# A change to a kernel

A Trainium2 kernel in raw Bass. Each change is traced through the code before it is run; then its result is given, and at the end why.

## The inputs

From the reference program:

~~~python
D_MODEL = 1024
BATCH = 1
SEQ = 1024
DEPTH = 1
DEC_BATCH = 8
DEC_SEQ = 16
PAST_LEN = 256
CHUNK = 64
HGRN_BLOCK = CHUNK // 4
A_HEADS = 4
A_DK = 128
A_DV = 128
A_WIDTH = A_HEADS * A_DV
B_WIDTH = D_MODEL // 2
CONV_W = 3
D_FF = 2816
N_IN = 4 * A_WIDTH + 3 * B_WIDTH
EPS = 1e-6
kernel_name = 'hybrid_hgrn2_shortconv_convffn_stream_step'
_drawn_inputs = setup_inputs
def setup_inputs(seed: int = 0) -> dict:
    key = jax.random.key(seed)
    ks = jax.random.split(key, 32)
    D = D_MODEL
    def nrm(k, shape, scale):
        return jax.random.normal(k, shape, jnp.float32) * scale
    return {
        'x_prompt': nrm(ks[0], (BATCH, SEQ, D), 1.0),
        'x_sample': nrm(ks[1], (DEC_BATCH, DEC_SEQ, D), 1.0),
        'state_hgrn': nrm(ks[2], (DEPTH, DEC_BATCH, A_HEADS, A_DK, A_DV), 0.5),
        'state_conv': nrm(ks[3], (DEPTH, DEC_BATCH, CONV_W - 1, B_WIDTH), 1.0),
        'state_ffn_conv': nrm(ks[4], (DEPTH, DEC_BATCH, CONV_W - 1, D_FF), 1.0),
        'c_prompt': nrm(ks[5], (BATCH, D), 1.0),
        'c_sample': nrm(ks[6], (DEC_BATCH, D), 1.0),
        'w_ada': nrm(ks[7], (DEPTH, D, 6 * D), 0.5 * D ** -0.5),
        'b_ada': nrm(ks[8], (DEPTH, 6 * D), 0.02),
        'g_pre_mix': 1.0 + nrm(ks[9], (DEPTH, D), 0.05),
        'g_post_mix': 1.0 + nrm(ks[10], (DEPTH, D), 0.05),
        'g_pre_ffn': 1.0 + nrm(ks[11], (DEPTH, D), 0.05),
        'g_post_ffn': 1.0 + nrm(ks[12], (DEPTH, D), 0.05),
        'w_in': nrm(ks[13], (DEPTH, D, N_IN), D ** -0.5),
        'hgrn_lb_logits': nrm(ks[14], (DEPTH, A_WIDTH), 1.0),
        'hgrn_norm': 1.0 + nrm(ks[15], (DEPTH, A_DV), 0.05),
        'w_pa': nrm(ks[16], (DEPTH, A_WIDTH, D), A_WIDTH ** -0.5),
        'conv_w': nrm(ks[17], (DEPTH, CONV_W, B_WIDTH), CONV_W ** -0.5),
        'w_pb': nrm(ks[18], (DEPTH, B_WIDTH, D), B_WIDTH ** -0.5),
        'w_bgate': nrm(ks[19], (DEPTH, D, 2 * D), D ** -0.5),
        'w_o': nrm(ks[20], (DEPTH, D, D), D ** -0.5),
        'w_up': nrm(ks[21], (DEPTH, D, 2 * D_FF), D ** -0.5),
        'ffn_conv_w': nrm(ks[22], (DEPTH, CONV_W, D_FF), CONV_W ** -0.5),
        'w_down': nrm(ks[23], (DEPTH, D_FF, D), D_FF ** -0.5),
    }
def setup_inputs(seed=0):
    import zlib
    import numpy as np
    out = dict(_drawn_inputs(seed))
    spreads = {}
    factors = {'state_hgrn': 8.0, 'g_post_mix': 3.64, 'g_post_ffn': 4.1, 'hgrn_norm': 5.395}
    for name, (base, spread) in spreads.items():
        noise = np.random.default_rng([zlib.crc32(name.encode()), seed]).standard_normal(out[name].shape)
        drawn = base * np.exp(spread * noise) if base else spread * noise
        out[name] = __import__('jax').numpy.asarray(drawn.astype(out[name].dtype))
    for name, factor in factors.items():
        out[name] = (out[name] * factor).astype(out[name].dtype)
    return out
~~~

## The kernel

This version passes the check below. Parts that the changes do not touch are left out, as marked.

~~~python
from contextlib import ExitStack
import concourse.bass as bass
from concourse import mybir
P = 128
F32 = mybir.dt.float32
F32R = mybir.dt.float32r
U32 = mybir.dt.uint32
ALU = mybir.AluOpType
ACT = mybir.ActivationFunctionType
NEG_HUGE = -3.0e38
LN_FLOOR = 2.0 ** -63
EPS = 1e-6
class Link:
    def __init__(self, eng, sem, base=0):
        self.eng, self.sem, self.base, self.n = eng, sem, base, 0
    def __call__(self, ins):
        self.n += 1
        ins.then_inc(self.sem, 1)
        self.eng.wait_ge(self.sem, self.base + self.n)
def build_trunk(nc, io):
    NP_, D = io["x_prompt"].shape[1:]
    NB, LS = io["x_sample"].shape[:2]
    DFF = io["w_down"].shape[1]
    AW = io["w_pa"].shape[1]
    BW = io["w_pb"].shape[1]
    H = AW // P
    T = NP_ + NB * LS
    KD = D // P
    KF = DFF // P
    KB = BW // P
    NT = T // P
    NPT = NP_ // P
    NG, G = 3, T // 3
    C = NB + 1
    HALF = D // 2
    assert NB * LS == P and G <= 512 and io["state_hgrn"].shape[0] == 1 and KF % 2 == 0
    assert NG * G == T and 2 * G <= NP_ < 3 * G and H == KB == 4 and H * P == 512
# ... lines 38 to 44 stand in the diff
    sems, kept, parts = {}, {}, [1]
    def sem(name):
        if name.startswith(("ws_", "late_")):
            if name not in kept:
                kept[name] = nc.alloc_semaphore(name)
            return kept[name]
        if name not in sems:
            sems[name] = nc.alloc_semaphore(f"{name}_part{parts[0]}")
        return sems[name]
# ... lines 54 to 58 left out
    def hold(sp, name, value):
        sp.wait_ge(sem(name), value)
        sp.sem_inc(sem("sp_passed"), 1)
    def sb(ctx, name, shape, dt=F32, side="left"):
        return ctx.enter_context(nc.sbuf_tensor(name, shape, dt, side=side))
    def pb(ctx, name, shape):
        return ctx.enter_context(nc.psum_tensor(name, shape, F32))
    def f32(ap):
        return ap.bitcast(F32)
    PASSES = ((0, 0), (0, 1), (1, 0))
    SLOTS = 2
    def give_slots(eng, names):
        for name in names:
            eng.sem_inc(sem(name), SLOTS)
# ... lines 73 to 76 left out
    def start_at_one(eng, names):
        for name in names:
            eng.sem_inc(sem(name), 1)
    class WeightStream:
# ... lines 81 to 85 left out
        def load(self, sp, u, s, src):
            k = src.shape[0] // P
            hold(sp, self.name + "_lo", u * 2 + (s + 1))
            sp.dma_start(self.raw[:, s, 0:k * P].rearrange("p (k m) -> p k m", m=P),
                         src.rearrange("(k p) m -> p k m", p=P)).then_inc(sem(f"{self.name}_in{s}"), 16)
        def split(self, pool, u, s, k):
            raw, hi, lo = self.raw[:, s, :k * P], self.halves[:, s, 0, :k * P], self.halves[:, s, 1, :k * P]
            pool.wait_ge(sem(f"{self.name}_in{s}"), u * 16 + 16)
            pool.wait_ge(sem(self.name + "_mm"), u * (2 * NG) + (s + 1) * NG)
            pool.tensor_tensor(hi, raw, ones[:, 0:1].to_broadcast([P, k * P]), ALU.mult).then_inc(sem(self.name + "_hi"), 1)
            pool.wait_ge(sem(self.name + "_hi"), u * 2 + (s + 1))
            pool.tensor_tensor(lo, raw, f32(hi), ALU.subtract).then_inc(sem(self.name + "_lo"), 1)
        def product(self, pe, u, s, k, moving, bank, between=None):
            pe.wait_ge(sem(self.name + "_lo"), u * 2 + (s + 3))
            for g in range(NG):
                out, free, value = bank(g)
                pe.wait_ge(sem(free), value)
                for j, (a, b) in enumerate(PASSES):
                    for kt in range(k):
                        last = pe.matmul(out[:, 0:G], self.halves[:, s, a, kt * P:(kt + 1) * P],
                                         moving[:, b, kt, g * G:(g + 1) * G],
                                         start=(j == 0 and kt == 0), stop=(j == 2 and kt == k - 1))
                    if j == 2:
                        last.then_inc(sem(self.name + "_mm"), 1)
                    if between is not None:
                        between(g * 3 + j)
        def arrived(self, eng, u, s, g=NG - 1):
            eng.wait_ge(sem(self.name + "_mm"), u * (2 * NG) + (s * NG + SLOTS * NG + g + 1))
    def groups(ps):
        return ps[:, :, 0:G]
    def by_group(ap):
        return ap.rearrange("p (g t) -> p g t", t=G)
    with top:
# ... lines 119 to 125 stand in the diff
        scale2 = sb(top, "scale2", [P, KD, C])
        shift2 = sb(top, "shift2", [P, KD, C])
        log_bounds = sb(top, "log_lower_bounds", [P, 2, H])
# ... lines 129 to 134 stand in the diff
        def two_slots(ps, name, u, s):
            return lambda g: (ps[s][:, g, :], f"{name}_pfree{s}", u + 1)
        def modulate(dve, name, u, s, pT, full, scale, shift, sample=False):
            t = u * 2 + s
            buf = full[:, s % full.shape[1], :].rearrange("p (k t) -> p k t", t=P)
            src = pT[:, s].rearrange("p a (k t) -> p (a k) t", t=P)
# ... lines 141 to 173 left out
        def transposes(pe, name, u, s, xn, pT):
            t = u * 2 + s
            pe.wait_ge(sem(name + "_xn"), t + 2)
            pe.wait_ge(sem(name + "_pT"), t + 1)
            for k in range(KD):
                last = pe.transpose(pT[:, s, k // 4, (k % 4) * P:(k % 4 + 1) * P], xn[:, s % xn.shape[1], k * P:(k + 1) * P],
                                    ident[:, :])
            last.then_inc(sem(name + "_xT"), 1)
        o_bada, o_fcw, o_gmix = 0, 6 * KD, 6 * KD + 3 * KF
        o_gffn = P
        o_cw = o_gffn + KD
# ... lines 185 to 240 stand in the diff
                    rows_in(1, o_lb - P, io["hgrn_lb_logits"].rearrange("a (k p) -> (a k) p", p=P))
                    rows_in(1, o_gpost - P, io["g_post_mix"].rearrange("a (k p) -> (a k) p", p=P))
# ... lines 243 to 245 left out
                    rows_in(0, o_gmix, io["g_pre_mix"].rearrange("a (k p) -> (a k) p", p=P))
                    fst = io["state_ffn_conv"].rearrange("a b w (k p) -> (a b w k) p", p=P)
# ... lines 248 to 269 stand in the diff
                    pool.affine_select(out=ident[:, :], in_=ident[:, :], compare_op=ALU.not_equal, fill=1.0,
# ... lines 271 to 289 stand in the diff
                        if following is not None:
                            act.wait_ge(sem("in_xn"), t + 1)
                            act.dma_start(xt[:, 1 - s], following).then_inc(sem(f"x_in{1 - s}"), 16)
                        act.wait_ge(sem(f"x_in{s}"), u * 16 + 16)
                        link = Link(act, sem("in_norm"), t * 3)
# ... lines 295 to 297 left out
                        act.wait_ge(sem("in_xT"), t + 1)
                        act.activation(xn[:, s], xt[:, s], ACT.Copy, scale=stat[:, s, 2:3]).then_inc(sem("in_xn"), 1)
                    with act.Fori(0, NPT // 2 - 1, 1) as i:
                        for s in range(2):
                            norm(i, s, xp_dram[bass.ds((i * 2 + s + 1) * P, P), :])
# ... lines 303 to 447 stand in the diff
                            u, s, hd = i * 3, n, i * 2 + n
                            ws.arrived(act, u, s)
                            act.activation(by_group(Q[:, hd, :]), groups(ps[s]), ACT.Silu).then_inc(sem(f"qfi_pfree{s}"), 1)
                        act.preload_act_table_set("natural_log_exp_and_others")
                        for n in range(2):
# ... lines 453 to 470 left out
                            act.dma_start(kfv_scratch[0, :, hd, :], kst[:, :]).then_inc(sem("k_out"), 16)
                            act.wait_ge(sem("f_done"), hd + 1)
                            act.dma_start(kfv_scratch[1, :, hd, :], lst[:, :]).then_inc(sem("f_out"), 16)
                        for n in range(2):
                            u, s, hd = i * 3 + 2, n, i * 2 + n
                            ws.arrived(act, u, s)
                            if hd:
                                act.wait_ge(sem("v_out"), 16 * hd)
# ... lines 479 to 503 stand in the diff
                        dve.wait_ge(sem("f_softplus"), hd + 1)
                        link(dve.scalar_tensor_tensor(step[0], z, 0.0, step[1], ALU.min, ALU.subtract))
                        if hd:
                            dve.wait_ge(sem("f_k"), hd)
                        dve.scalar_tensor_tensor(step[2], z, 0.0, step[1], ALU.max, ALU.add).then_inc(sem("f_kexp"), 1)
                        dve.wait_ge(sem("f_kexp"), hd + 1)
                        dve.sem_inc(sem(f"qfi_pfree{s}"), 1)
# ... lines 511 to 515 left out
                        dve.scalar_tensor_tensor(lst[:, :], ft[0][:, :], lb, ft[3][:, :], ALU.max, ALU.add) \
# ... lines 517 to 523 stand in the diff
        Kc = sb(rec, "k_chunk", [P, 2, HW])
# ... lines 525 to 535 left out
        S = sb(rec, "state", [P, HW])
        LEVELS = P.bit_length() - 1
        SLEVELS = LS.bit_length() - 1
# ... lines 539 to 586 left out
            act.wait_ge(sem(x + "ms"), c + 1)
# ... lines 588 to 647 left out
        def chunk_step(pe, x, u, s, tok, levels, step, inter, state_product):
# ... lines 649 to 660 left out
            elif step == "kd":
                pe.wait_ge(sem(x + "fin"), c * 2 + 2)
                pe.wait_ge(sem(x + "vt"), c + 1)
                for hd in range(H):
                    last = pe.transpose(head(pt, hd), head(Kd, hd), ident[:, :])
                last.then_inc(sem(x + "kdT"), 1)
            elif step == "o":
# ... lines 668 to 671 left out
                for hd in range(H):
                    pe.matmul(head(po, hd), head(vt, hd), head(A, hd), start=True, stop=x == "s_")
                    last = inter(hd)
# ... lines 675 to 681 left out
                pe.matmul(px[:, :], ones[:, :], Qb[:, :], start=True, stop=True).then_inc(sem(x + "ms"), 1)
            else:
# ... lines 684 to 687 left out
                for hd in range(H):
                    last = pe.matmul(pl[:, l % 2, hd * P // 2:(hd + 1) * P // 2], head(Kl[:, l % 2, :], hd),
                                     Ql[:, l % 2, hd * P // 2:(hd + 1) * P // 2], start=True, stop=True)
                last.then_inc(sem(x + "lev"), 1)
# ... lines 692 to 696 left out
        sctx = ExitStack()
        with sctx:
            S0 = [M[:, b // 2, b % 2 * HW:(b % 2 + 1) * HW] for b in range(NB)]
# ... lines 700 to 716 stand in the diff
                            .then_inc(sem("s_S0"), 16)
                    for n in (2, 3):
                        ws.load(sp, U0 + 1, n % 2, w_in[:, 3 * AW + n * P:3 * AW + (n + 1) * P])
                    sp.wait_ge(sem("gate_rows"), 1)
# ... lines 721 to 766 left out
                def _(dve):
                    def states():
# ... lines 769 to 783 left out
                                .then_inc(sem("s_new"), 1)
# ... lines 785 to 794 stand in the diff
                    dve.sem_inc(sem("gates_ready"), 1)
# ... lines 796 to 800 left out
                    dve.tensor_copy(gk[:, :, :], pgate[0:C * KD, 0:2 * P].rearrange("p (n t) -> p n t", n=2)) \
                        .then_inc(sem("gate_rows"), 1)
# ... lines 803 to 805 left out
                def _(pe):
                    def inter(hd):
                        if hd == 0:
                            pe.wait_ge(sem("s_S0"), 16 * NB)
                        for b in range(NB):
                            at = slice(hd * P + b * LS, hd * P + (b + 1) * LS)
                            last = pe.matmul(po[:, at], head(S0[b], hd), Qb[:, at], start=False,
                                             stop=(b == NB - 1), skip_group_check=True)
                        return last
                    def state_product(b):
                        pe.wait_ge(sem("s_kdm"), b + 1)
                        if b >= 2:
                            pe.wait_ge(sem("s_new"), b - 1)
# ... lines 819 to 837 stand in the diff
                            if callable(step):
# ... lines 839 to 842 left out
        ctx = ExitStack()
        with ctx:
            ring = pb(ctx, "p_ring", [P, 4, 512])
            U = sb(ctx, "conv_in", [P, 2 + NP_])
# ... lines 847 to 863 left out
            with nc.Block() as block:
# ... lines 865 to 886 left out
                def _(pool):
                    with pool.Fori(0, TURNS // 2, 1) as i:
                        for q in range(2, 8):
                            ws.split(pool, *slot(i, q), KD)
# ... lines 891 to 977 left out
                def _(pe):
                    FIRST = (0, 1, 2, 3, 5, 6, 7, 8, 9, 10, 11, 12)
# ... lines 980 to 1000 left out
        ctx = ExitStack()
# ... lines 1002 to 1024 left out
                def _(pool):
                    with pool.Fori(1, 2 * KD, 1) as j:
                        ws.split(pool, j + U0, 0, KD)
                        ws.split(pool, j + U0, 1, H)
                @block.tensor
                def _(pe):
                    for n, (_, _, u0) in enumerate(HALVES):
                        def turn(j):
                            local = j + n * KD
                            ws.product(pe, j + u0, 0, KD, h, two_slots(ps, "mix", local, 0))
                            if isinstance(j, int):
                                pe.wait_ge(sem("branch_lo"), (n + 1) * H)
                            ws.product(pe, j + u0, 1, H, branch, two_slots(ps, "mix", local, 1))
                        turn(0)
                        with pe.Fori(1, KD, 1) as j:
                            turn(j)
# ... lines 1041 to 1103 left out
        ctx = ExitStack()
# ... lines 1105 to 1274 left out
        ctx = ExitStack()
# ... lines 1276 to 1408 left out
                            .then_inc(sem("gate_rows"), 1)
                        act.activation(U[:, 2 + 2 * G:], gate[:, 2, 0:REST], ACT.Copy).then_inc(sem("gate_rows"), 1)
# ... lines 1411 to 1507 left out
    }
def kernel(**inputs):
# ... lines 1510 to 1516 stand in the diff
    for name, shape in outs.items():
        io[name] = nc.dram_tensor(name, tuple(shape), F32, kind="ExternalOutput").ap()
# ... lines 1519 to 1521 left out
~~~

## The check

Each version is built for the chip and then run in the instruction-level simulator with its race detector on. The run must end, and the outputs must be finite and agree with the reference within bounds. A version can fail by a data race, a semaphore race, a deadlock, NaN or inf, wrong values, a read of memory that it has not written, or a refusal by the build. The simulator fills memory that was never written with NaN and refuses most reads of bytes that still belong to an earlier tile.

## Change 1, to the kernel above

~~~diff
--- before.py
+++ after.py
@@ -38,7 +38,6 @@
     REST = NP_ - 2 * G
     w_in, w_bgate, w_up = io["w_in"][0], io["w_bgate"][0], io["w_up"][0]
     gate_scratch = nc.dram_tensor("gate_rows_scratch", (2, C, D), F32, kind="Internal").ap()
-    ada_scratch = nc.dram_tensor("ada_rows_scratch", (6, C, D), F32, kind="Internal").ap()
     kfv_scratch = nc.dram_tensor("k_logf_v_scratch", (3, P, H, T), F32, kind="Internal").ap()
     x1_scratch = nc.dram_tensor("x_after_mixer_scratch", (T, D), F32, kind="Internal").ap()
     top = ExitStack()
@@ -119,7 +118,6 @@
         ident = sb(top, "ident", [P, P])
         ones = sb(top, "ones", [P, P])
         eps = sb(top, "eps", [P, 1])
-        cs = sb(top, "silu_c", [P, C * KD])
         cols = sb(top, "param_cols", [P, 6 * P])
         scale1 = sb(top, "scale1", [P, KD, C])
         shift1 = sb(top, "shift1", [P, KD, C])
@@ -129,6 +127,9 @@
         log_lb, log_1mlb = log_bounds[:, 0, :], log_bounds[:, 1, :]
         new_conv = sb(top, "new_conv", [P, 2 * NB * KB + 2 * KB])
         new_ffn = sb(top, "new_ffn", [P, 2 * NB * KF + 2 * KF])
+        before_h = ExitStack()
+        wada_first = sb(before_h, "w_ada_first", [P, KD, 2 * D])
+        before_h.close()
         h = sb(top, "h", [P, 2, KD, T], F32R)
         Q = sb(top, "q", [P, H, T], side="right")
         M = sb(top, "middle", [P, KD, T])
@@ -185,56 +186,74 @@
         o_an = o_cw + 3 * KB
         o_lb = o_an + 1
         o_gpost = o_lb + H
-        o_c = o_gpost + 2 * KD
+        o_end = o_gpost + 2 * KD
         o_fst = 2 * P
         n_fst = 2 * NB * KF
         o_cst = 5 * P
         n_cst = 2 * NB * KB
-        stack_rows = [o_gmix + KD, o_c + C * KD - P, P, P, n_fst - 2 * P, n_cst]
+        stack_rows = [o_gmix + KD, o_end - P, P, P, n_fst - 2 * P, n_cst]
         assert max(stack_rows) <= P
         def state_ffn_cols(f):
             return cols[:, o_fst:o_fst + n_fst].rearrange("p (bw f) -> p f bw", f=KF)[:, f]
         mixer = ExitStack()
         ws = WeightStream("ws", sb(mixer, "ws_raw", [P, 2, KD * P]), sb(mixer, "ws_halves", [P, 2, 2, KD * P], F32R))
         bada = cols[:, o_bada:o_bada + 6 * KD].rearrange("p (s k) -> p s k", k=KD)
-        cs_k = cs[:, :].rearrange("p (c k) -> p k c", k=KD)
-        def ada_product(pe, out, w):
-            for k in range(KD):
-                last = pe.matmul(out, cs_k[:, k, :], w[:, k, :], start=(k == 0), stop=(k == KD - 1))
-            return last
-        def ada_rows(section, count):
-            return ada_scratch[section:section + count].rearrange("s c (k p) -> (c k) s p", p=P)
         def by_channel(ap):
             return ap.rearrange("p (c k) -> p k c", k=KD)
+        N_QFI = 3 * H
+        ROUND = 2 * D
+        SLICES = 4
+        ada = sb(mixer, "ada_rest", [P, 4, C * KD])
         ctx = ExitStack()
         with ctx:
-            rows = sb(ctx, "param_rows", [P, 6, P])
-            wada = sb(ctx, "w_ada_halves", [P, 2, KD, HALF])
-            arow = sb(ctx, "ada_rows", [C, 2, D])
-            ack = sb(ctx, "ada_rows_by_k", [C * KD, 2, P])
+            rows = sb(ctx, "param_rows", [P, 7, P])
+            cs = sb(ctx, "silu_c", [P, KD, 32])
+            wada = sb(ctx, "w_ada_slice", [P, SLICES, ROUND])
+            arow = sb(ctx, "ada_rows", [P, HALF])
             tiny = sb(ctx, "lb_steps", [P, 8, H])
             xt, xn = Q[:, 0:2, 0:D], Q[:, 2:4, 0:D]
             junk = sb(ctx, "squares", [P, D])
             stat = sb(ctx, "stat", [P, 2, 4])
-            pcol = pb(ctx, "p_cols", [P, 2, 512])
-            pada = pb(ctx, "p_ada", [P, 2, 512])
-            pT = pb(ctx, "p_xT", [P, 2, 2, 512])
+            pada = pb(ctx, "p_ada", [P, 512])
+            pcolumns = pb(ctx, "p_ada_columns", [P, 512])
+            first_psum = ExitStack()
+            pT = pb(first_psum, "p_xT", [P, 2, 2, 512])
+            pcol = pb(first_psum, "p_cols", [P, 2, 512])
+            first_psum.close()
+            ps = [pb(ctx, f"p_proj{s}", [P, NG, 512]) for s in range(2)]
             xp_dram = io["x_prompt"][0]
             xs_dram = io["x_sample"].rearrange("b l d -> (b l) d")
-            N_ROWS_IN = 15
-            def low_half(eng, k):
-                eng.wait_ge(sem("h_hi"), k + 1)
-                eng.tensor_tensor(h[:, 1, k, :], M[:, k, :], f32(h[:, 0, k, :]), ALU.subtract).then_inc(sem("h_lo"), 1)
+            N_ROWS_IN = 13
+            ft = [M[:, n, :] for n in range(4)]
+            kst, lst, vst = (M[:, 4 + n, :] for n in range(3))
+            AFTER = (2, 2, 2, 1, 1, 0)
+            assert sum(AFTER) == KD and H == 4 and ROUND == 4 * HALF
+            ada_w = io["w_ada"][0]
+            def piece(g):
+                return slice(g * G, (g + 1) * G)
+            def low_part(eng, g, k, name):
+                eng.wait_ge(sem("h_hi"), g * KD + k + 1)
+                eng.tensor_tensor(h[:, 1, k, piece(g)], M[:, k, piece(g)], f32(h[:, 0, k, piece(g)]), ALU.subtract) \
+                    .then_inc(sem(name), 1)
+            def ada_columns(section):
+                return pcolumns[:, :].rearrange("p (i b j c) -> p b c j i", i=4, b=2, c=32)[:, section, 0:C]
+            def ada_bias(section):
+                return bada[:, section, :].rearrange("p (j i) -> p j i", i=4).unsqueeze(1).to_broadcast([P, C, 2, 4])
             with nc.Block() as block:
                 @block.sync
                 def _(sp):
                     ws.start(sp)
-                    give_slots(sp, ["in_xT", "in_pT", "ada_row"])
-                    start_at_one(sp, ["in_xn"])
-                    def rows_in(stack, r, src):
-                        sp.dma_start(rows[r:r + src.shape[0], stack, :], src).then_inc(sem("rows_in"), 16)
-                    rows_in(1, o_c - P, io["c_prompt"].rearrange("b (k p) -> (b k) p", p=P))
-                    rows_in(1, o_c - P + KD, io["c_sample"].rearrange("b (k p) -> (b k) p", p=P))
+                    give_slots(sp, ["in_xT", "in_pT"])
+                    start_at_one(sp, ["in_xn", "qfi_pfree0", "qfi_pfree1"])
+                    sp.sem_inc(sem("ada_done"), SLICES)
+                    def rows_in(stack, r, src, name="rows_in"):
+                        sp.dma_start(rows[r:r + src.shape[0], stack, :], src).then_inc(sem(name), 16)
+                    def first_slice(k):
+                        sp.dma_start(wada_first[:, k, :], ada_w[k * P:(k + 1) * P, 0:ROUND]).then_inc(sem(f"wada_in{k}"), 16)
+                    rows_in(6, 0, io["c_prompt"].rearrange("b (k p) -> (b k) p", p=P), "c_in")
+                    rows_in(6, KD, io["c_sample"].rearrange("b (k p) -> (b k) p", p=P), "c_in")
+                    for k in range(2):
+                        first_slice(k)
                     rows_in(1, 0, io["g_pre_ffn"].rearrange("a (k p) -> (a k) p", p=P))
                     rows_in(1, o_cw - P, io["conv_w"].rearrange("a w (k p) -> (a w k) p", p=P))
                     rows_in(1, o_an - P, io["hgrn_norm"])
@@ -248,22 +267,31 @@
                     for n in range(3):
                         rows_in(2 + n, 0, fst[n * P:min((n + 1) * P, n_fst), :])
                     rows_in(5, 0, io["state_conv"].rearrange("a b w (k p) -> (a b w k) p", p=P))
-                    for m in range(4):
-                        if m >= 2:
-                            sp.wait_ge(sem("ada_half"), m - 1)
-                        col = (1 - m // 2) * D + m % 2 * HALF
-                        sp.dma_start(wada[:, m % 2], io["w_ada"][0, :, col:col + HALF]
-                                     .rearrange("(k p) n -> p k n", p=P)).then_inc(sem(f"wada_in{m % 2}"), 16)
+                    for k in range(2, KD):
+                        first_slice(k)
                     for s in range(2):
                         ws.load(sp, 0, s, w_in[:, s * P:(s + 1) * P])
-                    sp.wait_ge(sem("ada_row"), 4 + SLOTS)
-                    for n in range(2):
-                        sp.dma_start(ada_scratch[1 - n], arow[:, n, :]).then_inc(sem("ada_out"), 16)
-                    sp.wait_ge(sem("ada_out"), 32)
-                    sp.dma_start(ack[:, :, :], ada_rows(0, 2)).then_inc(sem("ada_back"), 16)
+                    def turn(i, ahead):
+                        m = 0
+                        for n in range(6):
+                            for _ in range(AFTER[n]):
+                                hold(sp, "ada_done", i * KD + (m + 1))
+                                sp.dma_start(wada[:, m % SLICES, :], ada_w[m * P:(m + 1) * P, bass.ds(i * ROUND + ROUND, ROUND)]) \
+                                    .then_inc(sem(f"wada_slice{m % SLICES}"), 16)
+                                m += 1
+                            ahead(i, n + 2)
+                    def qfi(i, n):
+                        if n < 6:
+                            ws.load(sp, i * 3 + n // 2, n % 2, w_in[:, bass.ds(i * (2 * P) + (n // 2 * AW + n % 2 * P), P)])
+                        else:
+                            qfi(i + 1, n - 6)
+                    turn(0, qfi)
+                    turn(1, lambda i, n: qfi(i, n) if n < 6 else
+                         ws.load(sp, N_QFI // 2, n % 2, w_in[:, 3 * AW + n % 2 * P:3 * AW + (n % 2 + 1) * P]))
                 @block.gpsimd
                 def _(pool):
                     pool.memset(ident[:, :], 0.0).then_inc(sem("ident_zero"), 1)
+                    pool.memset(cs[:, :, :], 0.0).then_inc(sem("cs_zero"), 1)
                     pool.memset(ones[:, :], 1.0).then_inc(sem("consts"), 1)
                     pool.memset(eps[:, :], EPS).then_inc(sem("consts"), 1)
                     pool.wait_ge(sem("ident_zero"), 1)
@@ -271,19 +299,19 @@
                                        base=0, pattern=[[-1, P]], channel_multiplier=1).then_inc(sem("ident"), 1)
                     for s in range(2):
                         ws.split(pool, 0, s, KD)
-                    for k in range(KD // 2):
-                        low_half(pool, k)
+                    for g in range(NG):
+                        for k in range(KD // 2):
+                            low_part(pool, g, k, "h_lo_pool")
+                    with pool.Fori(0, 2, 1) as i:
+                        for n in range(2, 8):
+                            ws.split(pool, i * 3 + n // 2, n % 2, KD)
                 @block.scalar
                 def _(act):
                     act.dma_start(xt[:, 0], xp_dram[0:P, :]).then_inc(sem("x_in0"), 16)
-                    act.wait_ge(sem("cols"), 6)
-                    act.activation(cs[:, :], cols[:, o_c:o_c + C * KD], ACT.Silu).then_inc(sem("cs"), 1)
+                    act.wait_ge(sem("c_T"), 1)
+                    act.wait_ge(sem("cs_zero"), 1)
+                    act.activation(cs[:, :, 0:C], by_channel(pcol[:, 1, 2 * P:2 * P + C * KD]), ACT.Silu).then_inc(sem("cs"), 1)
                     act.preload_act_table_set("natural_log_exp_and_others")
-                    act.wait_ge(sem("lb_shifted"), 1)
-                    act.activation(tiny[:, 1], tiny[:, 0], ACT.Exp).then_inc(sem("lb_exp"), 1)
-                    act.wait_ge(sem("lb_ready"), 1)
-                    act.activation(log_1mlb[:, :], tiny[:, 5], ACT.Ln).then_inc(sem("lb_logs"), 1)
-                    act.activation(tiny[:, 7], tiny[:, 6], ACT.Ln).then_inc(sem("lb_logs"), 1)
                     act.wait_ge(sem("consts"), 2)
                     def norm(u, s, following):
                         t = u * 2 + s
@@ -303,145 +331,15 @@
                     norm(NPT // 2 - 1, 0, xp_dram[(NPT - 1) * P:, :])
                     norm(NPT // 2 - 1, 1, xs_dram)
                     norm(NPT // 2, 0, None)
-                    for k in range(KD):
-                        act.wait_ge(sem("h_full"), k + 1)
-                        act.activation(h[:, 0, k, :], M[:, k, :], ACT.Copy).then_inc(sem("h_hi"), 1)
-                @block.vector
-                def _(dve):
-                    dve.wait_ge(sem("rows_T"), 1)
-                    for n, r in enumerate(stack_rows):
-                        dve.tensor_copy(cols[:, n * P:n * P + r], pcol[:, n // 4, (n % 4) * P:(n % 4) * P + r]) \
-                            .then_inc(sem("cols"), 1)
-                    dve.wait_ge(sem("cols"), 6)
-                    lg = cols[:, o_lb:o_lb + H]
-                    link = Link(dve, sem("lb_step"))
-                    dve.tensor_tensor(tiny[:, 0], lg, lg, ALU.subtract).then_inc(sem("lb_shifted"), 1)
-                    dve.wait_ge(sem("lb_exp"), 1)
-                    link(dve.reciprocal(tiny[:, 2], tiny[:, 1]))
-                    link(dve.tensor_tensor(tiny[:, 3], tiny[:, 1], tiny[:, 2], ALU.mult))
-                    link(dve.tensor_tensor(tiny[:, 4], tiny[:, 3], tiny[:, 3], ALU.subtract))
-                    link(dve.tensor_scalar(tiny[:, 5], tiny[:, 4], -1.0, 1.0, ALU.mult, ALU.add))
-                    link(dve.tensor_scalar(tiny[:, 6], tiny[:, 4], LN_FLOOR, None, ALU.max))
-                    dve.tensor_scalar(log_lb[:, :], tiny[:, 4], 0.0, NEG_HUGE, ALU.is_le, ALU.mult) \
-                        .then_inc(sem("lb_ready"), 1)
-                    dve.wait_ge(sem("lb_ready"), 1)
-                    dve.wait_ge(sem("lb_logs"), 2)
-                    dve.tensor_tensor(log_lb[:, :], log_lb[:, :], tiny[:, 7], ALU.add).then_inc(sem("lb_ready"), 1)
-                    def rows_of(i, m):
-                        dve.wait_ge(sem("ada_half"), i * 2 + (m + 1))
-                        dve.tensor_copy(arow[:, bass.ds(i, 1), m * HALF:(m + 1) * HALF], pada[0:C, m, :].unsqueeze(1)) \
-                            .then_inc(sem("ada_row"), 1)
-                    def keep_tile(u, s):
-                        t = u * 2 + s
-                        dve.wait_ge(sem("in_xT"), t + 3)
-                        dve.tensor_copy(M[:, :, bass.ds(t * P, P)], pT[:, s].rearrange("p a (k t) -> p (a k) t", t=P)) \
-                            .then_inc(sem("in_pT"), 1)
-                    with dve.Fori(0, 2, 1) as i:
-                        for m in range(2):
-                            rows_of(i, m)
-                            for s in range(2):
-                                keep_tile(i * 2 + m, s)
-                    keep_tile(NPT // 2, 0)
-                    dve.wait_ge(sem("ada_T"), 1)
-                    for n, dst in ((1, scale1), (0, shift1)):
-                        dve.tensor_tensor(dst[:, :, :], by_channel(pcol[:, 0, n * C * KD:(n + 1) * C * KD]),
-                                          bada[:, n, :].unsqueeze(2).to_broadcast([P, KD, C]), ALU.add) \
-                            .then_inc(sem("ada_sum"), 1)
-                    dve.wait_ge(sem("ada_sum"), 2)
-                    dve.scalar_tensor_tensor(scale1[:, :, :], scale1[:, :, :], 1.0,
-                                             cols[:, o_gmix:o_gmix + KD].unsqueeze(2).to_broadcast([P, KD, C]),
-                                             ALU.add, ALU.mult).then_inc(sem("ada_gain"), 1)
-                    dve.wait_ge(sem("ada_gain"), 1)
-                    dve.wait_ge(sem("in_pT"), NT + SLOTS)
-                    sample = M[:, :, NP_:].rearrange("p k (b l) -> p k b l", l=LS)
-                    for n, (op, par) in enumerate(((ALU.mult, scale1), (ALU.add, shift1))):
-                        dve.tensor_tensor(sample, sample, par[:, :, 1:C].unsqueeze(3).to_broadcast([P, KD, NB, LS]), op) \
-                            .then_inc(sem("h_sample"), 1)
-                        dve.wait_ge(sem("h_sample"), n + 1)
-                    for k in range(KD):
-                        dve.tensor_scalar(M[:, k, 0:NP_], M[:, k, 0:NP_], scale1[:, k, 0:1], shift1[:, k, 0:1],
-                                          ALU.mult, ALU.add).then_inc(sem("h_full"), 1)
-                    for k in range(KD // 2, KD):
-                        dve.wait_ge(sem("h_full"), k + 1)
-                        low_half(dve, k)
-                @block.tensor
-                def _(pe):
-                    pe.wait_ge(sem("ident"), 1)
-                    pe.wait_ge(sem("rows_in"), 16 * N_ROWS_IN)
-                    for n, r in enumerate(stack_rows):
-                        last = pe.transpose(pcol[:, n // 4, (n % 4) * P:(n % 4) * P + r], rows[0:r, n, :],
-                                            ident[0:r, 0:r])
-                    last.then_inc(sem("rows_T"), 1)
-                    pe.wait_ge(sem("cs"), 1)
-                    pe.wait_ge(sem("cols"), len(stack_rows))
-                    with pe.Fori(0, 2, 1) as i:
-                        for m in range(2):
-                            pe.wait_ge(sem(f"wada_in{m}"), i * 16 + 16)
-                            pe.wait_ge(sem("ada_row"), i * 2 + (m + 1))
-                            ada_product(pe, pada[0:C, m, :], wada[:, m]).then_inc(sem("ada_half"), 1)
-                            for s in range(2):
-                                transposes(pe, "in", i * 2 + m, s, xn, pT)
-                    transposes(pe, "in", NPT // 2, 0, xn, pT)
-                    pe.wait_ge(sem("ada_back"), 16)
-                    for n in range(2):
-                        last = pe.transpose(pcol[:, 0, n * C * KD:(n + 1) * C * KD], ack[:, n, :],
-                                            ident[0:C * KD, 0:C * KD])
-                    last.then_inc(sem("ada_T"), 1)
-        N_QFI = 3 * H
-        ctx = ExitStack()
-        with ctx:
-            ps = [pb(ctx, f"p_proj{s}", [P, NG, 512]) for s in range(2)]
-            pada = pb(ctx, "p_ada_chunk", [P, 2, 512])
-            ft = [M[:, n, :] for n in range(4)]
-            kst, lst, vst = (M[:, 4 + n, :] for n in range(3))
-            CHUNK = 2 * P
-            wada = sb(ctx, "w_ada_chunk", [P, 2, KD, CHUNK])
-            arow = sb(ctx, "ada_rows_rest", [C, 2 * D])
-            AFTER = (2, 2, 2, 1, 1, 0)
-            A_TURN = sum(AFTER)
-            assert A_TURN * CHUNK == 2 * D and H == 4
-            ada_w = io["w_ada"][0]
-            with nc.Block() as block:
-                @block.sync
-                def _(sp):
-                    for s in range(2):
-                        sp.sem_inc(sem(f"qfi_pfree{s}"), 1)
-                    give_slots(sp, ["ada_done", "ada_copied"])
-                    def turn(i, ahead):
-                        m = 0
-                        for n in range(6):
-                            for _ in range(AFTER[n]):
-                                hold(sp, "ada_done", i * A_TURN + (m + 1))
-                                sp.dma_start(wada[:, m % 2], ada_w[:, bass.ds(i * (2 * D) + 2 * D + m * CHUNK, CHUNK)]
-                                             .rearrange("(k p) n -> p k n", p=P)).then_inc(sem(f"wada_chunk{m % 2}"), 16)
-                                m += 1
-                            ahead(i, n + 2)
-                    def qfi(i, n):
-                        if n < 6:
-                            ws.load(sp, i * 3 + n // 2, n % 2, w_in[:, bass.ds(i * (2 * P) + (n // 2 * AW + n % 2 * P), P)])
-                        else:
-                            qfi(i + 1, n - 6)
-                    turn(0, qfi)
-                    turn(1, lambda i, n: qfi(i, n) if n < 6 else
-                         ws.load(sp, N_QFI // 2, n % 2, w_in[:, 3 * AW + n % 2 * P:3 * AW + (n % 2 + 1) * P]))
-                @block.gpsimd
-                def _(pool):
-                    with pool.Fori(0, 2, 1) as i:
-                        for n in range(2, 8):
-                            ws.split(pool, i * 3 + n // 2, n % 2, KD)
-                @block.tensor
-                def _(pe):
-                    with pe.Fori(0, 2, 1) as i:
-                        m = 0
-                        for n in range(6):
-                            ws.product(pe, i * 3 + n // 2, n % 2, KD, h, two_slots(ps, "qfi", i * 3 + n // 2, n % 2))
-                            for _ in range(AFTER[n]):
-                                pe.wait_ge(sem(f"wada_chunk{m % 2}"), i * (A_TURN // 2 * 16) + (m // 2 + 1) * 16)
-                                pe.wait_ge(sem("ada_copied"), i * A_TURN + (m + 1))
-                                ada_product(pe, pada[0:C, m % 2, 0:CHUNK], wada[:, m % 2]).then_inc(sem("ada_done"), 1)
-                                m += 1
-                @block.scalar
-                def _(act):
+                    act.wait_ge(sem("lb_shifted"), 1)
+                    act.activation(tiny[:, 1], tiny[:, 0], ACT.Exp).then_inc(sem("lb_exp"), 1)
+                    act.wait_ge(sem("lb_ready"), 1)
+                    act.activation(log_1mlb[:, :], tiny[:, 5], ACT.Ln).then_inc(sem("lb_logs"), 1)
+                    act.activation(tiny[:, 7], tiny[:, 6], ACT.Ln).then_inc(sem("lb_logs"), 1)
+                    for g in range(NG):
+                        for k in range(KD):
+                            act.wait_ge(sem("h_full"), g * KD + k + 1)
+                            act.activation(h[:, 0, k, piece(g)], M[:, k, piece(g)], ACT.Copy).then_inc(sem("h_hi"), 1)
                     link = Link(act, sem("f_act"))
                     for i in range(2):
                         for n in range(2):
@@ -479,25 +377,69 @@
                             act.activation(by_group(vst[:, :]), groups(ps[s]), ACT.Copy).then_inc(sem(f"qfi_pfree{s}"), 1)
                             act.wait_ge(sem(f"qfi_pfree{s}"), 3 * i + 4)
                             act.dma_start(kfv_scratch[2, :, hd, :], vst[:, :]).then_inc(sem("v_out"), 16)
-                        act.wait_ge(sem("ada_copied"), (i + 1) * A_TURN + SLOTS)
-                        act.dma_start(ada_scratch[2 + 2 * i:4 + 2 * i].rearrange("s c d -> c s d"),
-                                      arow[:, :].rearrange("c (s d) -> c s d", s=2)).then_inc(sem("ada_out2"), 16)
-                    act.wait_ge(sem("ada_out2"), 32)
                     for name in ("k_out", "f_out", "v_out"):
                         act.wait_ge(sem(name), 16 * H)
                 @block.vector
                 def _(dve):
+                    def keep_tile(t):
+                        dve.wait_ge(sem("in_xT"), t + 3)
+                        dve.tensor_copy(M[:, :, t * P:(t + 1) * P], pT[:, t % 2].rearrange("p a (k t) -> p (a k) t", t=P)) \
+                            .then_inc(sem("in_pT"), 1)
+                    def keep_rows(i):
+                        dve.wait_ge(sem("ada_done"), SLICES + i * KD)
+                        dve.tensor_copy(arow[:, :], pada[:, :]).then_inc(sem("ada_rows"), 1)
+                    for t in range(4):
+                        keep_tile(t)
+                    dve.wait_ge(sem("rows_T"), 1)
+                    for n, r in enumerate(stack_rows):
+                        dve.tensor_copy(cols[:, n * P:n * P + r], pcol[:, n // 4, (n % 4) * P:(n % 4) * P + r]) \
+                            .then_inc(sem("cols"), 1)
+                    for t in range(4, NT):
+                        keep_tile(t)
+                    dve.wait_ge(sem("cols"), 6)
+                    lg = cols[:, o_lb:o_lb + H]
+                    link = Link(dve, sem("lb_step"))
+                    dve.tensor_tensor(tiny[:, 0], lg, lg, ALU.subtract).then_inc(sem("lb_shifted"), 1)
+                    dve.wait_ge(sem("lb_exp"), 1)
+                    link(dve.reciprocal(tiny[:, 2], tiny[:, 1]))
+                    link(dve.tensor_tensor(tiny[:, 3], tiny[:, 1], tiny[:, 2], ALU.mult))
+                    link(dve.tensor_tensor(tiny[:, 4], tiny[:, 3], tiny[:, 3], ALU.subtract))
+                    link(dve.tensor_scalar(tiny[:, 5], tiny[:, 4], -1.0, 1.0, ALU.mult, ALU.add))
+                    link(dve.tensor_scalar(tiny[:, 6], tiny[:, 4], LN_FLOOR, None, ALU.max))
+                    dve.tensor_scalar(log_lb[:, :], tiny[:, 4], 0.0, NEG_HUGE, ALU.is_le, ALU.mult) \
+                        .then_inc(sem("lb_ready"), 1)
+                    dve.wait_ge(sem("lb_ready"), 1)
+                    dve.wait_ge(sem("lb_logs"), 2)
+                    dve.tensor_tensor(log_lb[:, :], log_lb[:, :], tiny[:, 7], ALU.add).then_inc(sem("lb_ready"), 1)
+                    dve.wait_ge(sem("ada_first"), 1)
+                    dve.tensor_copy(arow[:, :], pada[:, :]).then_inc(sem("ada_rows"), 1)
+                    dve.wait_ge(sem("ada_T"), 1)
+                    for n, dst in ((1, scale1), (0, shift1)):
+                        dve.tensor_tensor(dst[:, :, :].rearrange("p (j i) c -> p c j i", i=4), ada_columns(n), ada_bias(n),
+                                          ALU.add).then_inc(sem("ada_sum"), 1)
+                    dve.wait_ge(sem("ada_sum"), 2)
+                    dve.scalar_tensor_tensor(scale1[:, :, :], scale1[:, :, :], 1.0,
+                                             cols[:, o_gmix:o_gmix + KD].unsqueeze(2).to_broadcast([P, KD, C]),
+                                             ALU.add, ALU.mult).then_inc(sem("ada_gain"), 1)
+                    dve.wait_ge(sem("ada_gain"), 1)
+                    dve.wait_ge(sem("in_pT"), NT + SLOTS)
+                    sample = M[:, :, NP_:].rearrange("p k (b l) -> p k b l", l=LS)
+                    for g in range(NG):
+                        if g == NG - 1:
+                            for n, (op, par) in enumerate(((ALU.mult, scale1), (ALU.add, shift1))):
+                                dve.tensor_tensor(sample, sample, par[:, :, 1:C].unsqueeze(3).to_broadcast([P, KD, NB, LS]), op) \
+                                    .then_inc(sem("h_sample"), 1)
+                                dve.wait_ge(sem("h_sample"), n + 1)
+                        for k in range(KD):
+                            prompt = M[:, k, g * G:min((g + 1) * G, NP_)]
+                            dve.tensor_scalar(prompt, prompt, scale1[:, k, 0:1], shift1[:, k, 0:1],
+                                              ALU.mult, ALU.add).then_inc(sem("h_full"), 1)
+                        for k in range(KD // 2, KD):
+                            dve.wait_ge(sem("h_full"), g * KD + k + 1)
+                            low_part(dve, g, k, "h_lo_dve")
                     link = Link(dve, sem("f_dve"))
-                    def keep_rows(i, chunks):
-                        for m in chunks:
-                            dve.wait_ge(sem("ada_done"), i * A_TURN + m + 1 + SLOTS)
-                            if i:
-                                dve.wait_ge(sem("ada_out2"), 16)
-                            dve.tensor_copy(arow[:, m * CHUNK:(m + 1) * CHUNK], pada[0:C, m % 2, 0:CHUNK]) \
-                                .then_inc(sem("ada_copied"), 1)
                     for hd in range(H):
                         i, s = hd // 2, hd % 2
-                        keep_rows(i, range(4) if s == 0 else range(4, 6))
                         z, step = groups(ps[s]), [by_group(f[:, :]) for f in ft]
                         lb = log_lb[:, hd:hd + 1]
                         ws.arrived(dve, i * 3 + 1, s)
@@ -517,7 +459,67 @@
                             .then_inc(sem("f_done"), 1)
                         dve.wait_ge(sem("f_done"), hd + 1)
                         if s == 1:
-                            keep_rows(i, range(6, A_TURN))
+                            keep_rows(i + 1)
+                            dve.wait_ge(sem("ada_T"), i + 2)
+                            for n in range(2):
+                                dve.tensor_tensor(ada[:, 2 * i + n, :].rearrange("p (c j i) -> p c j i", j=2, i=4), ada_columns(n),
+                                                  ada_bias(2 + 2 * i + n), ALU.add).then_inc(sem("ada_sum"), 1)
+                @block.tensor
+                def _(pe):
+                    def ada_slice(k, w, done=None):
+                        for j in range(4):
+                            last = pe.matmul(pada[32 * j:32 * j + 32, :], cs[:, k, :], w[:, j * HALF:(j + 1) * HALF],
+                                             start=(k == 0), stop=(k == KD - 1))
+                        return last
+                    def ada_transposes(n):
+                        pe.wait_ge(sem("ada_rows"), n)
+                        if n > 1:
+                            pe.wait_ge(sem("ada_sum"), 2 * (n - 1))
+                        for i in range(4):
+                            last = pe.transpose(pcolumns[:, i * P:(i + 1) * P], arow[:, i * P:(i + 1) * P], ident[:, :])
+                        last.then_inc(sem("ada_T"), 1)
+                    pe.wait_ge(sem("ident"), 1)
+                    pe.wait_ge(sem("c_in"), 32)
+                    pe.transpose(pcol[:, 1, 2 * P:2 * P + C * KD], rows[0:C * KD, 6, :], ident[0:C * KD, 0:C * KD]) \
+                        .then_inc(sem("c_T"), 1)
+                    pe.wait_ge(sem("cs"), 1)
+                    for k in range(KD):
+                        if k == 3:
+                            pe.wait_ge(sem("rows_in"), 16 * N_ROWS_IN)
+                            for n, r in enumerate(stack_rows):
+                                last = pe.transpose(pcol[:, n // 4, (n % 4) * P:(n % 4) * P + r], rows[0:r, n, :],
+                                                    ident[0:r, 0:r])
+                            last.then_inc(sem("rows_T"), 1)
+                        pe.wait_ge(sem(f"wada_in{k}"), 16)
+                        last = ada_slice(k, wada_first[:, k])
+                        if k == KD - 1:
+                            last.then_inc(sem("ada_first"), 1)
+                        transposes(pe, "in", k // 2, k % 2, xn, pT)
+                    transposes(pe, "in", NPT // 2, 0, xn, pT)
+                    ada_transposes(1)
+                    def h_ready(run):
+                        g, j = divmod(run, 3)
+                        if j == 0:
+                            pe.wait_ge(sem("h_lo_pool"), (g + 1) * KD // 2)
+                            pe.wait_ge(sem("h_lo_dve"), (g + 1) * KD // 2)
+                        elif j == 2 and g < NG - 1:
+                            pe.wait_ge(sem("h_hi"), (g + 2) * KD)
+                    def turn(i, first):
+                        m = 0
+                        for n in range(6):
+                            if first and n == 0:
+                                pe.wait_ge(sem("h_hi"), KD)
+                            ws.product(pe, i * 3 + n // 2, n % 2, KD, h, two_slots(ps, "qfi", i * 3 + n // 2, n % 2),
+                                       h_ready if first and n == 0 else None)
+                            for _ in range(AFTER[n]):
+                                pe.wait_ge(sem(f"wada_slice{m % SLICES}"), i * (KD // SLICES * 16) + (m // SLICES + 1) * 16)
+                                if m == 0:
+                                    pe.wait_ge(sem("ada_rows"), i + 1)
+                                ada_slice(m, wada[:, m % SLICES]).then_inc(sem("ada_done"), 1)
+                                m += 1
+                        ada_transposes(i + 2)
+                    turn(0, True)
+                    turn(1, False)
         rec = ExitStack()
         HW = H * P
         R = sb(rec, "decay_in", [P, 2, HW])
@@ -700,17 +702,13 @@
             kdm = sb(sctx, "kd_of_stream", [P, HW])
             in_stream = sb(sctx, "in_stream", [P, NB])
             pst = [pt, px]
-            ack = sb(sctx, "ada_rest_by_k", [C * KD, 4, P])
-            ada = sb(sctx, "ada_rest", [P, 4, C * KD])
             gk = sb(sctx, "gates_by_k", [C * KD, 2, P])
-            pada = pb(sctx, "p_ada_cols", [P, 512])
-            pgate = pada
+            pgate = pb(sctx, "p_gate_rows", [P, 512])
             gring = pb(sctx, "p_g", [P, NG, 512])
             with nc.Block() as block:
                 @block.sync
                 def _(sp):
                     start_at_one(sp, ["s_" + n for n in CHUNK_STARTS] + [f"g_ring{g}" for g in range(NG)])
-                    sp.dma_start(ack[:, :, :], ada_rows(2, 4)).then_inc(sem("ada_back"), 16)
                     load_chunk(sp, "s_", 0, 0, slice(NP_, T), None)
                     for b in range(NB):
                         sp.dma_start(heads(S0[b]), io["state_hgrn"][0, b].rearrange("h k v -> k h v")) \
@@ -785,10 +783,7 @@
                         dve.wait_ge(sem("s_new"), NB)
                         dve.sem_inc(sem("s_state"), H)
                     link = Link(dve, sem("ada_cols"))
-                    dve.wait_ge(sem("ada_T"), 1)
                     rest = ada[:, :, :].rearrange("p s (c k) -> p s c k", k=KD)
-                    link(dve.tensor_tensor(rest, pada[:, 0:4 * C * KD].rearrange("p (s c k) -> p s c k", s=4, k=KD),
-                                           bada[:, 2:6, :].unsqueeze(2).to_broadcast([P, 4, C, KD]), ALU.add))
                     for n in range(2):
                         link(dve.tensor_tensor(rest[:, 3 * n], rest[:, 3 * n], cols[:, o_gpost + n * KD:o_gpost + (n + 1) * KD]
                                                .unsqueeze(1).to_broadcast([P, C, KD]), ALU.mult))
@@ -819,19 +814,14 @@
                         for hd in range(H):
                             last = pe.matmul(head(pst[b % 2], hd), head(kdm, hd), head(vt, hd), start=True, stop=True)
                         last.then_inc(sem("s_mm"), 1)
-                    def ada_columns():
-                        pe.wait_ge(sem("ada_back"), 16)
-                        for n in range(4):
-                            last = pe.transpose(pada[:, n * C * KD:(n + 1) * C * KD], ack[:, n, :], ident[0:C * KD, 0:C * KD])
-                        last.then_inc(sem("ada_T"), 1)
                     def gate_rows():
                         pe.wait_ge(sem("gates_ready"), 1)
                         for n in range(2):
                             last = pe.transpose(pgate[0:C * KD, n * P:(n + 1) * P], ada[:, 3 * n, :], ident[:, :])
                         last.then_inc(sem("gates_T"), 1)
-                    steps = {2: ada_columns, 4: gate_rows, 6: "in", 7: 0, 9: 1, 10: 2, 12: 3, 14: "kd", 16: "o", 32: "ms"}
+                    steps = {2: gate_rows, 6: "in", 7: 0, 9: 1, 10: 2, 12: 3, 14: "kd", 16: "o", 32: "ms"}
                     steps.update({18 + 3 * b // 2: f"state{b}" for b in range(NB)})
-                    assert SLEVELS == 4 and len(steps) == 10 + NB
+                    assert SLEVELS == 4 and len(steps) == 9 + NB
                     for n in range(H):
                         def between(run):
                             step = steps.get(n * 9 + run)
@@ -1510,7 +1500,7 @@
     import numpy as np
     import concourse.bacc as bacc
     from concourse.bass_utils import run_bass_kernel_spmd
-    nc = bacc.Bacc("TRN2", target_bir_lowering=False, num_devices=1)
+    nc = bacc.Bacc("TRN2", target_bir_lowering=False, num_devices=1, dynamic_dma_scratch_size=1024)
     arrays = {name: np.ascontiguousarray(inputs[name]) for name in _ORDER}
     io = {name: nc.dram_tensor(name, a.shape, F32, kind="ExternalInput").ap() for name, a in arrays.items()}
     outs = output_shapes({name: tuple(a.shape) for name, a in arrays.items()})
~~~

### Trace

1. Hunks in order.
- `ada_scratch` and top-level `cs` go.
- `wada_first` ([P, KD, 2D]) is opened and closed just before `h`, so the two share bytes.
- Parts 1 and 2 merge into one block. `rows` gets a 7th stack, `cs` becomes [P, KD, 32], and `wada` has 4 slots. `pada` and `pcolumns` take one bank each. `pT`+`pcol` (6 banks) are freed and `ps` takes the same 6.
- SP: `c_in`, `wada_in0..7`, `wada_slice0..3`, `ada_done` seeded with 4.
- Pool: `cs` memset, `low_part` by group, the split loop.
- ACT/DVE/PE streams are joined, with `h_hi`, `h_full`, `h_lo_pool`, `h_lo_dve`, `ada_rows`, `ada_T`, `ada_sum`.
- The stream part loses `ack` and `ada_columns`; `gate_rows` moves from step 4 to 2.
- `dynamic_dma_scratch_size=1024`.

2. Numbers: T=1152, G=384, NT=9, C=9, KD=8, ROUND=2048, HALF=512. PSUM: 1+1+6 = 8 banks, with pT on banks 2-5, pcol on 6-7, ps[0] on 2-4 and ps[1] on 5-7. SBUF for the merged block: top about 136180 bytes, mixer 8192+16384+1152=25728, ctx 3584+1024+32768+2048+128+4096+32=43680. That is about 205.6 kB, against about 212,800 even with the old 16 KiB scratch. The later parts gain at most about 864 bytes and are given 15 KiB.

3. Start of PE. `c_in` reaches 32, then one transpose writes pcol bank 1 columns 256:328 from `rows[0:72, 6]`, which both c DMAs fill (8+64 rows). ACT waits `c_T` and `cs_zero`, and writes `cs[:, :, 0:C]`. Can the stack transposes at k==3 hit bank 1 while ACT reads it? PE waited `cs` before the loop, so no. Columns 9..31 of `cs` are zero from Pool's memset, ordered through ACT's wait. N_ROWS_IN is 15 minus the two c loads, 13. That agrees.

4. `pada[32*j:32*j+32, :]` with a [P, 32] stationary operand and 512 moving columns: output start partitions 0, 32, 64, 96 are the column tiles that the Trainium skill's tensor-engine page allows, and 512 fp32 is one bank. Does `start` of j=1 clear the bits of j=0? The PSUM page makes the zero region bank × written quadrant, so the four groups stay independent. All 128 partitions are written, so `arow` holds no NaN.

5. Tile ring. `in_pT` and `in_xT` start at 2. PE tile t waits in_pT t+1; DVE keeps tile t at in_xT t+3. At k=3 PE waits `rows_in` and posts `rows_T` before tile 3. DVE keeps tiles 0-3, then waits `rows_T`, which PE has already issued. Tile 6 needs keep 4, after the `cols` copies, which need only `rows_T`. The ninth tile is u=4, s=0. ACT finishes all norms before it waits `lb_shifted`, which DVE posts after its keeps. No cycle.

6. Index check. arow[32j+c, 128i+p] is transposed to pcolumns[p, 128i+32j+c]. With j split as (b, j), `"p (i b j c) -> p b c j i"` reads column 128i+64b+32j+c: section b, channel block 4j+i. Bias and `scale1` split k as (j i) with i=4, so they match. In the rest, turn i reads columns 2048(i+1), sections 2+2i and 3+2i, and writes `ada[:, 2*i+n]`. Shapes [P, 9, 2, 4] have three free dims, and only one input is in PSUM.

7. Does `h` overwrite `wada_first` too early? 65536 bytes of `h`'s 73728 are shared. The first h write is ACT's, at h_full 1. DVE posts it after `ada_T`, after `ada_rows`, after `ada_first`, which the last matmul of k=7 posts. PE had waited all eight `wada_in` before that. The Pool and DVE writes to h[:,1] wait `h_hi`, behind the same chain.

8. Do the ps banks collide with pT or pcol reads? The first product waits `h_hi` 8. That follows h_full, which DVE posts after waiting in_pT 11 = 9+2 (all keeps done) and cols 6. ACT's read of pcol was before `cs`. Ordered.

9. Group pipeline. Product 0 runs j=0 with hi of g=0 (h_hi 8). After run 0 the waits are h_lo_pool 4 and h_lo_dve 4. After run 2, h_hi 16. After run 3, 8 and 8. After run 5, h_hi 24. After run 6, 12 and 12. Pool gives 4 per group (k 0-3), DVE 4 (k 4-7). In the last group the sample columns are finished, with waits, before the first h_full of g=2, and the prompt slice is 768:1024. Exact.

10. M is reused as ft, kst, lst, vst with no block barrier now. Who could still read M? ACT (h_hi), Pool and DVE low parts. Visible writers come after `ws.arrived` of the f or v product; lines 453-470 are left out, but they follow the q stage's arrivals. PE issued those products after h_lo 12/12. Q over xt/xn: Silu writes after product 0 arrived, which PE issued after the last transpose. log_1mlb is ordered by DVE's lb_logs wait and ACT's later h_full wait.

11. Ada slices. Holds are 1..16 on a seed of 4: m=0..3 pass at once; m=4 needs slice 0, which PE runs after product 0; turn 1 m=0 holds 9, slice 4, after product 2. Loads for the needed products are already issued: turn 0 n=2 has loaded up to product 3. Turn 1 m=4 holds 13, its slice 0 after product 6, with products to 9 loaded. PE's waits per slot: 16, 32, then 48, 64, two loads a turn. All met.

12. `keep_rows(1)` waits ada_done 12 = 4+8, `keep_rows(2)` 20. `pada` is restarted only at ada_rows 1 and 2. `pcolumns` is rewritten only at ada_sum 2 and 4. `arow` is rewritten only after ada_T 1 and 2. Can PE's `ada_transposes(2)` block DVE at hd=1? DVE needs products 2 and 3 and ACT's f stage, all issued before it. `ada_transposes(3)` needs hd=3, likewise issued.

13. Stream part: `ada` is complete across the block end. DVE's first link now multiplies it. `gate_rows` at step 2 waits `gates_ready`; DVE formerly reached that place and waited there for a PE step also at 2, so it needs no later PE step. The count is 9+8. State keys 18..28 clash with none.

14. Left open: lines 54-58 (how parts reset semaphores) and how the builder treats handles closed early, `wada_first`, pT and pcol. Nothing printed makes either fail, since addresses are fixed and every new tile is written before it is read. Nothing found breaks. The riskiest access is `h` over `wada_first`, closed by `dve.wait_ge(sem("ada_first"), 1)` ahead of every h_full. A pass is expected.

Verdict before the run: it passes the check (chance of passing: 80 in 100).

### Result

The version failed with a data race.

~~~text
RaceCondition: Single-core race (core 0)
READ(ones) without proper synchronization with prior op WRITE(ones) which is Pool instruction #7, but this READ is only synchronized with Pool instructions through #5.
Prior Instruction I-177 :  PL Memset out=[dt.float32@ones_set:[[128, 128], [1, 128]]] mode=Const constant=1065353216  update:S[consts_part1]++1
Current Instruction I-185 :  PL TensorTensor wait:S[ws_mm]>=3 out=[dt.float32r@ws_halves_set:[[4096, 128], [1, 1024]]] in=[dt.float32@ws_raw_set:[[2048, 128], [1, 1024]], dt.float32@ones_set:[[128, 128], [0, 1024]]] op=AluOpType.mult  update:S[ws_hi]++1
~~~

## Trying a fix

The message names Pool's own memset of `ones` (#7, which increments `consts`) and a read of `ones` by the first multiply of `ws.split` (I-185). Pool's last wait on itself is `ident_zero` at 1, the memset of `ident`; that agrees with "through #5", with the memset of `cs` in between as #6. The wait on `ws_mm` at 3 is met by the initial slots and orders nothing after `ones`. Formerly SP waited for `ada_half` before `ws.load`; PE posted it after waiting for `ident`, incremented by Pool's later `affine_select`. So the wait on `ws_in0` carried the order. The change drops the `ada_half` waits, and the weights can arrive independently of Pool. Pool therefore needs its own wait: `consts` at 2, once, ahead of every split. `cs` and `eps` already have waits on ACT.

~~~diff
--- before.py
+++ after.py
@@ -296,4 +296,5 @@
                     pool.memset(eps[:, :], EPS).then_inc(sem("consts"), 1)
                     pool.wait_ge(sem("ident_zero"), 1)
+                    pool.wait_ge(sem("consts"), 2)
                     pool.affine_select(out=ident[:, :], in_=ident[:, :], compare_op=ALU.not_equal, fill=1.0,
                                        base=0, pattern=[[-1, P]], channel_multiplier=1).then_inc(sem("ident"), 1)
~~~

Only the memsets of `ones` and `eps` increment `consts`, so 2 means that both have completed, and no later increment can upset the wait. Both are issued before it and need nothing from another engine, so no deadlock arises. The splits in the loop follow the same wait. No space is added. The remaining risk is a second fault behind this early stop, most likely in the four interleaved groups of `pada` or in the reused bytes of `h` and `ps`. Chance of passing: 80 in 100.

The patched version passed the check.

The run confirms that the wait for `consts` at 2 closes the race and that no further fault shows in the check; a chip was not run. The patch cures the fault, and the change keeps all its parts. It gives up a little: `affine_select` now waits for `ones` and `eps` too. That the initial slots meet `ws_mm` at 3 rests on `ws.start`, left out, though `arrived` adds `SLOTS * NG`.

## Why change 1 failed

The deciding rule is the check's: a Pool read needs a wait or an explicit drain that covers its own engine's earlier write of those bytes.

The chip is unclear. Both operands start at partition 0, so each Q7 core reads what it wrote; the Trainium skill's GPSIMD page documents stale reads across different cores.

The trace in hindsight. No step visited Pool's `ones`. Step 1 lists "Pool: `cs` memset, `low_part` by group, the split loop", and later steps take up the memset of `cs` and `low_part`, never the operands of `split`. The removed `ada_half` waits in SP's hunk were never listed with what they had ordered. Following them back through PE to Pool would have shown that `ws_in0` no longer stood behind the memset.

Step 14 is false where it says "A pass is expected", as is the verdict after it. Its choice of `h` over `wada_first` as the riskiest access was misplaced: the race lay elsewhere, and the patched version passed with that overlap unchanged. The recount of steps 9, 11 and 12 holds.

To carry over. When a change removes a wait from the queue that issues a load, trace which earlier writes the load's semaphore used to order for its consumer, including writes by the consumer's own engine, and check that another completion wait or an explicit drain still covers them.
